# A change to a kernel

A Trainium2 kernel in raw Bass. Each change is traced through the code before it is run; then its result is given, and at the end why.

## The inputs

From the reference program:

~~~python
D_MODEL = 1024
BATCH = 1
SEQ = 512
DEPTH = 1
N_META = 16
BLOCK = 128
META_PAD = BLOCK - N_META
RET_HEADS = 4
RET_DK = D_MODEL // 8
RET_DV = D_MODEL // 4
DIFF_HEADS = 8
DIFF_HD = D_MODEL // 16
DIFF_VD = 2 * DIFF_HD
CONV_WIDTH = D_MODEL
CONV_K = 3
N_BRANCH = 3
BRANCH_W = D_MODEL
D_FF = 4 * D_MODEL
EPS = 1e-6
NEG_INF = -1e30
IN_WIDTHS = (RET_HEADS * RET_DK, RET_HEADS * RET_DK, RET_HEADS * RET_DV, RET_HEADS * RET_DV,
             2 * DIFF_HEADS * DIFF_HD, 2 * DIFF_HEADS * DIFF_HD, DIFF_HEADS * DIFF_VD,
             CONV_WIDTH, CONV_WIDTH, CONV_WIDTH, N_BRANCH * D_MODEL)
D_IN = sum(IN_WIDTHS)
GRID_W = 64
CTX_LEN = 256
N_HEADS_NA = 8
HEAD_DIM_NA = 64
WIN_H = 8
WIN_W = 16
NA_QCOLS = 16
NA_KCOLS = 32
N_HEADS_MLA = 8
MLA_Q_RANK = 768
MLA_KV_RANK = 256
MLA_NOPE_DIM = 64
MLA_ROPE_DIM = 32
MLA_V_DIM = 64
D_FF_2 = 2816
ROPE_BASE = 10000.0
RMS_EPS = 1e-6
ATTN_QBLOCK = 128
N_MOD = 9
HALF_STEP = 0.5
NA_WIDTH = N_HEADS_NA * HEAD_DIM_NA
def setup_inputs(seed=0):
    out = dict(first_inputs(seed))
    for name, value in second_inputs(seed + 1).items():
        if name != "x":
            out[name + "_2"] = value
    return out
def setup_inputs(seed=0):
    import zlib
    import numpy as np
    out = dict(_drawn_inputs(seed))
    spreads = {}
    factors = {'diff_subln_w': 7.076,
     'norm2_w': 3.551,
     'final_norm_w': 2.859,
     'norm_g_2': 5.271,
     'b_gate_2': 5.153,
     'g_q_lora_2': 8.0,
     'g_kv_lora_2': 8.0,
     'rpb_2': 8.0}
    for name, (base, spread) in spreads.items():
        noise = np.random.default_rng([zlib.crc32(name.encode()), seed]).standard_normal(out[name].shape)
        drawn = base * np.exp(spread * noise) if base else spread * noise
        out[name] = jnp.asarray(drawn.astype(out[name].dtype))
    for name, factor in factors.items():
        out[name] = (out[name] * factor).astype(out[name].dtype)
    return out
~~~

## The kernel

This version passes the check below. Parts that the changes do not touch are left out, as marked.

~~~python
import math
from contextlib import ExitStack
import numpy as np
import concourse.bass as bass
from concourse import mybir
F32 = mybir.dt.float32
F32R = mybir.dt.float32r
ALU = mybir.AluOpType
ACT = mybir.ActivationFunctionType
AX = mybir.AxisListType.X
P = 128
D = 1024
KC = D // P
SEQ = 512
META = 16
T1 = META + SEQ
# ... lines 17 to 21 left out
TILES = [(0, META)] + [(META + P * t, P) for t in range(NT)]
RET_H, RET_DK, RET_DV = 4, P, 2 * P
DIFF_H = 8
W_RQ, W_RK, W_RV, W_RG = 0, 512, 1024, 2048
# ... lines 26 to 29 left out
GRID_W, GRID_H = 64, 8
# ... lines 31 to 37 left out
NA_START = [8 * min(max(16 * t - 8, 0), 32) for t in range(NT)]
# ... lines 39 to 42 left out
    at = 0
# ... lines 44 to 49 left out
def shape_constants():
# ... lines 51 to 59 left out
    put("slope8", 8.0 * 2.0 ** -(np.arange(DIFF_H) + 1.0)[None, :])
# ... lines 61 to 63 left out
    for t in (0, 1, 3):
        ws = np.clip(16 * t + b - 8, 0, GRID_W - 16)
        kc = NA_START[t] // GRID_H + a
        kinds.append(np.where((kc >= ws) & (kc < ws + 16), 0.0, NEG))
# ... lines 68 to 86 left out
class Count:
    def __init__(self, base, *terms):
        self.base, self.terms = base, terms
    def __add__(self, n):
        return Count(self.base + n, *self.terms)
    @property
    def slot(self):
        return self.base % 2
    def value(self, add=0):
        v = self.base + add
        for reg, step in self.terms:
            v = reg * step + v
# ... lines 99 to 104 stand in the diff
def val(count):
    return count.value() if isinstance(count, Count) else count
def alone(eng, passed):
    eng.sem_inc(passed, 1)
U_RET = 0
U_BR = [RET_H * 6, RET_H * 6 + 16 + DIFF_H * 3, RET_H * 6 + 32 + DIFF_H * 3 + KC * 3]
U_DIFF = U_BR[0] + 16
# ... lines 112 to 122 left out
G1 = [(0, T1 // 2), (T1 // 2, T1 // 2)]
# ... lines 124 to 126 left out
def build(nc, I, out):
    with ExitStack() as ctx:
# ... lines 129 to 133 left out
        def at(name, off, shape, dt=F32):
            return nc.alloc_sbuf_tensor_at(name, [P] + list(shape), dt, offset=base0 + off)
        top = [0]
        def seq(name, shape, dt=F32):
# ... lines 138 to 154 left out
        PH = top[0]
        def cst(name, lo=0, hi=P):
            a, n = _C[name]
            return const[lo:hi, a:a + n]
# ... lines 159 to 162 left out
        ACT_B = KC * T1 * 4
        X = at("x1", PH, [KC, T1])
        HH = at("h_hi", PH + ACT_B, [KC, T1], F32R)
        HL = at("h_lo", PH + 2 * ACT_B, [KC, T1], F32R)
# ... lines 167 to 169 left out
        SCR = PH + 6 * ACT_B
        tmp = [at(f"tmp{s}", SCR + s * 4 * T1, [T1]) for s in range(2)]
        sqb = [at(f"square{s}", SCR + (2 + s) * 4 * T1, [T1]) for s in range(2)]
        ssq = at("ssq", SCR + 4 * 4 * T1, [T1])
        rstd = at("rstd", SCR + 5 * 4 * T1, [T1])
        S1 = SCR + 6 * 4 * T1
# ... lines 176 to 185 left out
        rY = at("ret_y", o, [5, RET_DV]); o += 4 * 5 * RET_DV
        bst = at("bn_stats", o, [5, 6]); o += 128
        bag = at("bn_aggr", o, [5, 2]); o += 64
        rvar = at("ret_var", o, [5]); o += 32
# ... lines 190 to 197 stand in the diff
        dT = [at(f"diff_pT{s}", o + s * 4 * 5 * P, [5, P]) for s in range(2)]; o += 8 * 5 * P
        dV = at("diff_v", o, [5, P]); o += 20 * P
        dO = at("diff_o", o, [5, P]); o += 20 * P
        dOn = at("diff_on", o, [5, P]); o += 20 * P
# ... lines 202 to 285 left out
        G = [ps(f"unit_acc{s}", 1024) for s in range(2)]
# ... lines 287 to 289 left out
        lo_split = sem("lo_split")
        unit_done = sem("unit_done")
        evicted = [sem(f"evicted{s}") for s in range(2)]
# ... lines 293 to 317 left out
        br_lo = sem("branch_ready")
        mg_add = sem("merged_added"); mg_hi = sem("merged_hi_done")
        d_bias = sem("diff_bias_ready"); d_qk = sem("diff_qk"); d_log = sem("diff_logits"); d_exp = sem("diff_exp")
        d_att = sem("diff_att"); d_tr = sem("diff_tr"); d_at = sem("diff_at"); d_pv = sem("diff_pv")
        d_o = sem("diff_o_out"); d_vt = sem("diff_vt"); d_v = sem("diff_v_ready"); d_ss = sem("diff_ss_ready")
        d_pow = sem("diff_pow"); d_on = sem("diff_on_ready"); d_ot = sem("diff_ot"); d_hi = sem("diff_hi")
# ... lines 324 to 341 left out
        def two(ap, n):
            return ap.rearrange("p (s n) -> p s n", s=2)
        def acc(t, geo, rows=P, lo=0):
            n = geo[0][1]
            if len(geo) == 1:
                return t[lo:rows, 0:n]
            return t[:, :].rearrange("p (s n) -> p s n", s=2)[lo:rows, :, 0:n]
# ... lines 349 to 353 left out
        def landed(eng, v):
            eng.wait_ge(raw_landed[v.slot], val(Count(16 * (v.base // 2) + 16, *((r, 8 * st) for r, st in v.terms))))
# ... lines 356 to 360 left out
        def _(sp):
# ... lines 362 to 376 left out
            def load(u, src, kc, n):
                if u.terms or u.base >= 2:
                    sp.wait_ge(lo_split, val(u + (-1)))
                if u.terms:
                    alone(sp, sp_passed)
                sp.dma_start(raw[u.slot][:, 0:kc, 0:n], src.rearrange("(k p) n -> p k n", p=P)).then_inc(
# ... lines 383 to 394 left out
            def ret_cols(h, k):
                c, step = ((W_RQ, P), (W_RK, P), (W_RV, 256), (W_RV + P, 256), (W_RG, 256), (W_RG + P, 256))[k]
# ... lines 397 to 440 left out
            def load_swiglu(base, w1, w3, w2):
                with sp.Fori(0, 2) as part:
                    with sp.Fori(0, 8) as n:
                        for e, w in enumerate((w1, w3)):
                            load(Count(base + e, (part, 24), (n, 2)), cols(w, part * D + n * P), KC, P)
                    with sp.Fori(0, 4) as i:
                        for e in range(2):
                            load(Count(base + 16 + e, (part, 24), (i, 2)),
                                 I[w2][0, bass.ds(part * D, D), bass.ds(i * 256 + e * P, P)], KC, P)
                with sp.Fori(0, 6) as n:
                    for e, w in enumerate((w1, w3)):
                        load(Count(base + 48 + e, (n, 2)), cols(w, n * P + 2 * D), KC, P)
                with sp.Fori(0, 4) as i:
                    for e in range(2):
                        load(Count(base + 60 + e, (i, 2)),
# ... lines 456 to 463 left out
            with sp.Fori(0, 2) as i:
                for e in range(2):
                    for k, c in enumerate((W_QA, W_KA, W_VA)):
# ... lines 467 to 487 left out
                sp.dma_start(grid[16 * t:16 * t + 16, :, :], orow[t % 2][:, :]).then_inc(o_st[t % 2], 16)
            for s in range(2):
                sp.wait_ge(o_st[s], 32)
        @block.tensor
# ... lines 492 to 509 stand in the diff
                pe.wait_ge(nrm_add, NSQ[norms[0]])
                for j, (a, m) in enumerate(geo):
                    last = pe.matmul(A[0][:, 512 * j:512 * j + m], ones, src[:, a:a + m], start=True, stop=True)
                last.then_inc(nrm_sum, 1)
# ... lines 514 to 520 left out
            for c in range(KC):
                if c >= 2:
                    pe.wait_ge(xT_out, val(c - 1))
                for t, (q0, n) in enumerate(TILES):
                    dst = A[c % 2][:, 512:512 + n] if t == 0 else A[c % 2][:, P * (t - 1):P * t]
                    last = tr(dst, xt[t][0:n, P * c:P * (c + 1)], n)
                last.then_inc(xT_done, 1)
            sum_squares(ssq, G1)
            def retention(h):
                u = Count(U_RET, (h, 6))
                for k in range(3):
                    unit(u + k, HH, HL, G1, ready=(ap_lo, 0) if k == 0 else None)
                for s in range(2):
                    pe.wait_ge(evicted[s], val(u.turns() + 2))
                for c, (q0, n) in enumerate(TILES):
# ... lines 536 to 543 left out
                unit(u + 3, HH, HL, G1)
                for s in range(2):
                    pe.wait_ge(evicted[s], val(u.turns() + 3))
                pe.wait_ge(r_st, val(Count(5, (h, 5))))
                for half in range(2):
                    for t, (q0, n) in reversed(list(enumerate(TILES))):
                        a = (t - 1) * RET_DV + half * P
                        dst = A[1][0:n, half * P:half * P + P] if t == 0 else A[0][:, a:a + P]
                        last = tr(dst, rvT[half][:, q0:q0 + n])
                last.then_inc(r_vt, 1)
                unit(u + 4, HH, HL, G1)
                pe.wait_ge(r_v, val(Count(1, (h, 1))))
                for t, (q0, n) in reversed(list(enumerate(TILES))):
                    dst = A[1][0:n, 0:RET_DV] if t == 0 else A[0][:, (t - 1) * RET_DV:t * RET_DV]
                    for c in range(t, -1, -1):
                        k0, kn = TILES[c]
                        a = ST_AT[c] + q0 - k0
                        last = pe.matmul(dst, rST[0:kn, a:a + n], rV[0:kn, c, :], start=(c == t), stop=(c == 0))
                last.then_inc(r_pv, 1)
                unit(u + 5, HH, HL, G1)
                pe.wait_ge(r_y, val(Count(1, (h, 1))))
                for half in range(2):
                    for t, (q0, n) in reversed(list(enumerate(TILES))):
# ... lines 567 to 570 left out
                retention(h)
            def merge(r):
                with pe.Fori(0, KC) as n:
                    u = Count(U_BR[r], (n, 2))
# ... lines 575 to 585 stand in the diff
                    for m in range(2):
                        r = slice(64 * m, 64 * m + 64)
                        last = pe.matmul(A[0][0:n, 512 * m:512 * m + min(w, 512)], dq[r, q0:q0 + n],
                                         dk[r, 0:min(w, 512)], start=True, stop=True)
                    if w > 512:
                        for m in range(2):
                            r = slice(64 * m, 64 * m + 64)
                            last = pe.matmul(A[1][0:n, 512 * m:512 * m + w - 512], dq[r, q0:q0 + n],
                                             dk[r, 512:w], start=True, stop=True)
# ... lines 595 to 603 stand in the diff
                    for c in range(t, 0, -1):
                        tr(A[1][:, 512 + P * (c - 1):512 + P * (c - 1) + n],
                           p[0:n, TILES[c][0]:TILES[c][0] + P], n)
# ... lines 607 to 615 stand in the diff
                        kn = TILES[c][1]
# ... lines 617 to 657 stand in the diff
                    unit(Count(U_CONV + k, (i, 6)), HH, HL, G1)
            merge(2)
            def ada_unit(a):
                pe.wait_ge(ada_landed[a.slot], val(Count(16 * (a.base // 2) + 16, *((r, 8 * st) for r, st in a.terms))))
                dst = A[1][:, bass.ds(a.value() * 2 + 512, 2)]
                for k in range(KC):
                    last = pe.matmul(dst, araw[a.slot][:, k, :], silu_c[:, k, :], start=(k == 0), stop=(k == KC - 1))
                last.then_inc(ada_used, 1)
            pe.wait_ge(cols_act, 1)
            for n in range(KC):
                unit(Count(U_OUT + n), MH, ML, G1, ready=(m_lo, 0))
                ada_unit(Count(n))
            sum_squares(ssq, G1)
            with pe.Fori(0, FF1 // D) as part:
                with pe.Fori(0, 4) as i:
                    for e in range(2):
                        unit(Count(U_FF + e, (part, 16), (i, 2)), HH, HL, G1, ready=(ap_lo, KC))
                        ada_unit(Count(8 + e, (part, 16), (i, 2)))
                with pe.Fori(0, 4) as i:
                    for e in range(2):
                        u = Count(U_FF + 8 + e, (part, 16), (i, 2))
                        pe.wait_ge(ff_lo, val(Count(8, (part, 8))))
                        unit(u, BH, BL, G1)
                        ada_unit(Count(16 + e, (part, 16), (i, 2)))
            sum_squares(ssq, G1)
# ... lines 683 to 692 left out
            def swiglu(base, geo, ap0, f0):
                with pe.Fori(0, 2) as part:
                    with pe.Fori(0, 8) as n:
                        for e in range(2):
                            unit(Count(base + e, (part, 24), (n, 2)), H2H, H2L, geo,
                                 ready=(ap_lo, ap0) if e == 0 else None)
                    with pe.Fori(0, 4) as i:
                        for e in range(2):
                            pe.wait_ge(ff_lo, val(Count(f0 + 8, (part, 8))))
                            unit(Count(base + 16 + e, (part, 24), (i, 2)), UH2, UL2, geo)
# ... lines 703 to 712 left out
            def na_pair(p, u):
                for k in range(3):
                    unit(u + k, H2H, H2L, GL if k == 0 else G2, ready=(ap_lo, 3 * KC) if k == 0 else None)
                for k in range(3):
                    pe.wait_ge(evicted[(u + k).slot], val((u + k).turns() + 2))
# ... lines 718 to 728 left out
                def qk(s):
                    e, t = divmod(s, NT)
                    if s >= 2:
                        pe.wait_ge(n_exp, val(at_(s - 1)))
                    r = slice(64 * e, 64 * e + 64)
                    a = CTX + NA_START[t]
                    q = nq[r, P * t:P * t + P]
                    b = 512 * (s % 2)
                    pe.matmul(A[0][:, b:b + 256], q, nk[r, a:a + 256], start=True, stop=True)
                    pe.matmul(A[0][:, b + 256:b + 512], q, nk[r, 0:CTX], start=True, stop=True).then_inc(n_qk, 1)
# ... lines 739 to 785 left out
            def mla_head(h):
                u = Count(U_MLA, (h, 2))
                unit(u, CQH, CQL, GS, kc=6, n=QK)
                pe.wait_ge(evicted[u.slot], val(u.turns() + 2))
                pe.matmul(A[1][0:QK, 0:SEQ], cst("rot", 0, QK), mq[0:QK, :], start=True, stop=True).then_inc(k_rot, 1)
                unit(u + 1, CKH, CKL, G2, kc=2)
                pe.wait_ge(evicted[(u + 1).slot], val((u + 1).turns() + 2))
# ... lines 793 to 797 left out
                def qk(t):
                    if t:
                        pe.wait_ge(k_exp, val(Count(t, (h, 4))))
                    for a, m in ((0, 512), (512, T2 - 512)):
                        last = pe.matmul(A[0][:, a:a + m], mq[0:QK, P * t:P * t + P], mk[0:QK, a:a + m],
                                         start=True, stop=True)
                    last.then_inc(k_qk, 1)
# ... lines 805 to 866 left out
        def _(act):
            for s in range(2):
                act.sem_inc(evicted[s], 1)
            def split(v):
                act.drain()
                landed(act, v)
                if v.terms or v.base >= 2:
                    act.wait_ge(unit_done, val(v + (-1)))
                act.activation(wh[v.slot][:, :, :], raw[v.slot][:, :, :], ACT.Copy).then_inc(hi_split, 1)
            def done(u):
                act.drain()
                act.wait_ge(unit_done, val(u + 1))
# ... lines 879 to 884 left out
            def root(dst, geo, features):
# ... lines 886 to 890 left out
                act.activation(like(dst[:, n0:n1], geo), acc(A[0], geo), ACT.Sqrt, bias=eps_col,
                               scale=1.0 / features).then_inc(nrm_root, 1)
            def hi_part(dst, src):
                nap[0] += 1
                act.wait_ge(ap_tmp, nap[0])
                act.activation(dst, src, ACT.Copy).then_inc(ap_hi, 1)
# ... lines 897 to 906 left out
            root(rstd, G1, D)
            for c in range(KC):
                hi_part(HH[:, c, :], tmp[c % 2][:, :])
            with act.Fori(0, RET_H) as h:
                u = Count(U_RET, (h, 6))
                for k, dst in enumerate((rq, rk, rvT[0], rvT[1])):
                    done(u + k)
                    act.activation(two(dst[:, :], T1 // 2), acc(G[k % 2], G1), ACT.Copy).then_inc(evicted[k % 2], 1)
                    split(u + k + 2)
                act.wait_ge(r_vt, val(Count(1, (h, 1))))
                act.activation(rV[:, 1:5, :], A[0][:, :].rearrange("p (t n) -> p t n", t=4), ACT.Copy)
                act.activation(rV[0:META, 0, :], A[1][0:META, 0:RET_DV], ACT.Copy).then_inc(r_v, 1)
                for k in (4, 5):
                    done(u + k)
                    act.activation(two(rg[k - 4][:, :], T1 // 2), acc(G[k % 2], G1), ACT.Silu).then_inc(
                        evicted[k % 2], 1)
                    split(u + k + 2)
                for half in range(2):
                    act.wait_ge(r_tmp, val(Count(half + 1, (h, 2))))
                    act.activation(BH[:, bass.ds(h * 2 + half, 1), :], tmp[half][:, :].unsqueeze(1),
                                   ACT.Copy).then_inc(r_hi, 1)
            def merge(r):
                with act.Fori(0, KC) as n:
                    u = Count(U_BR[r], (n, 2))
                    done(u)
                    act.wait_ge(evicted[(u + -1).slot], val((u + -1).turns() + 2))
                    act.activation(two(sg[0][:, :], T1 // 2), acc(G[u.slot], G1), ACT.Sigmoid).then_inc(
                        evicted[u.slot], 1)
                    split(u + 2)
                    split(u + 3)
                    if r == 2:
# ... lines 938 to 946 stand in the diff
                    act.wait_ge(d_log, val(cnt(5 - t)))
                    for m in range(2):
                        p = dL[t % 2][m][0:n, 0:q0 + n]
                        last = act.activation(p, p, ACT.Exp, bias=dnb[0:n, t % 2, m:m + 1], scale=0.125,
                                              accum_out=dsum[0:n, t % 2, m:m + 1])
                    last.then_inc(d_exp, 1)
                def copy_pT(t):
                    q0, n = TILES[t]
                    act.drain()
                    act.wait_ge(d_tr, val(cnt(5 - t)))
                    last = act.activation(dT[t % 2][0:META, 0, 0:n], meta_pT(t, n), ACT.Copy)
                    if t:
                        last = act.activation(dT[t % 2][:, 1:t + 1, :],
                                              A[1][:, 512:512 + P * t].rearrange("p (c n) -> p c n", n=P), ACT.Copy)
                    last.then_inc(d_at, 1)
                def out_o(t):
                    q0, n = TILES[t]
                    act.drain()
                    act.wait_ge(d_pv, val(cnt(5 - t)))
                    act.activation(dO[0:n, t, :], A[1][0:n, 256:384], ACT.Copy)
                    act.activation(dsq[0:n, :], A[1][0:n, 256:384], ACT.Square,
                                   accum_out=dss[0:n, t:t + 1]).then_inc(d_o, 1)
                head = i * 2 + e
# ... lines 970 to 989 stand in the diff
                copy_pT(3)
                exps(1)
# ... lines 992 to 1011 stand in the diff
                    u = Count(U_CONV + 3 * e, (i, 6))
                    for k, dst in enumerate((cb, cc)):
                        s = (u + k).slot
                        done(u + k)
                        act.activation(two(dst[:, :], T1 // 2), acc(G[s], G1), ACT.Copy).then_inc(evicted[s], 1)
# ... lines 1017 to 1019 left out
                    act.activation(BH[:, bass.ds(i * 2 + e, 1), :], cy[:, :].unsqueeze(1), ACT.Copy).then_inc(c_hi, 1)
            merge(2)
            for n in range(KC):
                u = Count(U_OUT + n)
                split(u + 2)
                act.wait_ge(evicted[u.slot], val(u.turns() + 2))
                square(X[:, n, :], sqb, T1)
            root(rstd, G1, D)
            for c in range(KC):
                hi_part(HH[:, c, :], tmp[c % 2][:, :])
            with act.Fori(0, FF1 // D) as part:
                with act.Fori(0, 4) as i:
                    for e in range(2):
                        u = Count(U_FF + e, (part, 16), (i, 2))
                        done(u)
                        act.activation(two(sqb[0][:, :], T1 // 2), acc(G[u.slot], G1), ACT.Relu).then_inc(ff_r, 1)
                        split(u + 2)
                        act.wait_ge(evicted[u.slot], val(u.turns() + 2))
                        act.activation(BH[:, bass.ds(i * 2 + e, 1), :], sqb[1][:, :].unsqueeze(1),
                                       ACT.Copy).then_inc(ff_hi, 1)
                with act.Fori(0, 4) as i:
                    for e in range(2):
                        split(Count(U_FF + 10 + e, (part, 16), (i, 2)))
            for s in range(2):
                u = Count(U_FA - 2 + s)
                act.wait_ge(evicted[u.slot], val(u.turns() + 2))
# ... lines 1046 to 1048 left out
            root(rstd, G1, D)
            def squares2(src, n0, ready):
                act.drain()
                act.wait_ge(ap_lo, nap[0])
                for c in range(KC):
                    ready(c)
# ... lines 1055 to 1072 left out
            def swiglu(base, geo, n0, f0, final):
                g0 = geo[0][0]
                def up(u, n):
                    done(u)
                    act.activation(like(tm2[0][:, n0:T2], geo), acc(G[u.slot], geo), ACT.Silu).then_inc(
# ... lines 1078 to 1080 left out
                    act.wait_ge(evicted[(u + 1).slot], val((u + 1).turns() + 2))
                    act.activation(UH2[:, bass.ds(n, 1), n0:T2], tm2[1][:, n0:T2].unsqueeze(1),
                                   ACT.Copy).then_inc(ff_hi, 1)
# ... lines 1084 to 1096 left out
                for u in last_two:
                    act.wait_ge(evicted[u.slot], val(u.turns() + 2))
# ... lines 1099 to 1104 left out
            with act.Fori(0, 2) as i:
                for p in range(2):
                    u = Count(U_NA + 3 * p, (i, 6))
                    for k, (dst, geo) in enumerate(((nq, GL), (nk, G2), (nvT, G2))):
                        s = (u + k).slot
                        done(u + k)
                        act.activation(like(dst[:, :], geo), acc(G[s], geo), ACT.Copy).then_inc(evicted[s], 1)
# ... lines 1112 to 1120 left out
            for c in range(4):
                act.wait_ge(n_ot, c + 1)
                act.activation(NA_OH[:, c, :], A[c % 2][:, 0:SEQ], ACT.Copy).then_inc(n_hi, 1)
# ... lines 1124 to 1126 left out
            for k in range(2):
                u = Count(U_LORA + k)
                done(u)
                act.activation(two(ckvT[:, k, :], T2 // 2), acc(G[u.slot], G2), ACT.Copy).then_inc(evicted[u.slot], 1)
# ... lines 1131 to 1135 left out
            act.activation(two(mkr[:, :], T2 // 2)[0:QK], acc(G[u.slot], G2, QK), ACT.Copy).then_inc(evicted[u.slot], 1)
# ... lines 1137 to 1141 left out
            for k in range(6):
                u = Count(U_LORA + 3 + k)
                done(u)
                act.activation(cqT[:, k, :], acc(G[u.slot], GS), ACT.Copy).then_inc(evicted[u.slot], 1)
# ... lines 1146 to 1152 left out
            with act.Fori(0, 8) as h:
                u = Count(U_MLA, (h, 2))
                done(u)
                act.activation(mq[0:QK, :], acc(G[u.slot], GS, QK), ACT.Copy).then_inc(evicted[u.slot], 1)
# ... lines 1157 to 1160 left out
                act.activation(two(mvT[:, :], T2 // 2)[NOPE:P], acc(G[s], G2, P, NOPE), ACT.Copy).then_inc(evicted[s], 1)
                split(u + 3)
                def exps(t):
                    b = t % 2
                    act.drain()
                    act.wait_ge(k_log, val(Count(t + 1, (h, 4))))
                    act.activation(mP[b][:, :], A[0][:, 0:T2], ACT.Exp, bias=mst[:, b, 1:2], scale=QK ** -0.5,
                                   accum_out=mst[:, b, 2:3]).then_inc(k_exp, 1)
                exps(0)
                for t in range(NT):
# ... lines 1171 to 1174 left out
                    act.activation(mT[b][:, 0:4, :], A[1][:, 0:512].rearrange("p (c n) -> p c n", n=P),
                                   ACT.Copy).then_inc(k_at, 1)
            for c in range(4):
                act.wait_ge(k_ot, c + 1)
                act.activation(ML_OH[:, c, :], A[c % 2][:, 0:SEQ], ACT.Copy).then_inc(k_hi, 1)
            with act.Fori(0, KC) as n:
# ... lines 1181 to 1189 left out
                act.activation(MH2[:, bass.ds(n, 1), :], tm2[0][:, 0:SEQ].unsqueeze(1), ACT.Copy).then_inc(mg_hi, 1)
            with act.Fori(0, 4) as i:
                for e in range(2):
                    u = Count(U_OUT2 + e, (i, 2))
                    done(u)
                    act.activation(Y2[:, bass.ds(i * 2 + e, 1), CTX:T2], acc(G[u.slot], GS).unsqueeze(1),
                                   ACT.Copy).then_inc(evicted[u.slot], 1)
# ... lines 1197 to 1207 left out
        def _(pool):
# ... lines 1209 to 1212 left out
            with pool.Fori(0, DIFF_H) as h:
                pool.wait_ge(d_ss, val(Count(1, (h, 1))))
                pool.tensor_tensor(dpow[:, :], dss2[:, :], minus_half[:, 0:5], ALU.pow).then_inc(d_pow, 1)
# ... lines 1216 to 1229 left out
        def _(dve):
            def split(v):
                dve.wait_ge(hi_split, val(v + 1))
                s = v.slot
                dve.tensor_tensor(wl[s][:, :, :], raw[s][:, :, :], wh[s][:, :, :].bitcast(F32),
                                  ALU.subtract).then_inc(lo_split, 1)
            def done(u):
                dve.drain()
                dve.wait_ge(unit_done, val(u + 1))
            nsq, nroot, nap = [0], [0], [0]
            def add_square(dst, buf, n, first):
# ... lines 1241 to 1244 left out
                if first:
                    dve.tensor_copy(dst, b).then_inc(nrm_add, 1)
                else:
                    dve.tensor_tensor(dst, dst, b, ALU.add).then_inc(nrm_add, 1)
# ... lines 1249 to 1254 left out
            def scaled(chunks, bufs, hi, lo, scale):
                n0 = nap[0]
                def low(c):
                    dve.wait_ge(ap_hi, n0 + c + 1)
                    dve.tensor_tensor(lo(c), bufs(c), hi(c).bitcast(F32), ALU.subtract).then_inc(ap_lo, 1)
# ... lines 1260 to 1296 left out
            with dve.Fori(0, RET_H) as h:
# ... lines 1298 to 1312 left out
                for t, (q0, n) in enumerate(TILES):
                    dve.bn_stats(bst[0:n, t, :], head_psum(t, n))
                dve.drain()
                for t, (q0, n) in enumerate(TILES):
# ... lines 1317 to 1321 left out
                for t, (q0, n) in enumerate(TILES):
# ... lines 1323 to 1333 left out
                for half in range(2):
                    dve.wait_ge(r_hi, val(Count(half + 1, (h, 2))))
                    dve.tensor_tensor(BL[:, bass.ds(h * 2 + half, 1), :], tmp[half][:, :].unsqueeze(1),
                                      BH[:, bass.ds(h * 2 + half, 1), :].bitcast(F32), ALU.subtract).then_inc(br_lo, 1)
                dve.drain()
            def merge(r):
                with dve.Fori(0, KC) as n:
                    u = Count(U_BR[r], (n, 2))
                    split(u + 2)
                    done(u + 1)
                    s = (u + 1).slot
                    g = two(sg[0][:, :], T1 // 2)
                    mg = MG[:, bass.ds(n, 1), :]
                    if r == 0:
                        dve.tensor_tensor(mg.rearrange("p a (s n) -> p (a s) n", s=2), acc(G[s], G1), g,
                                          ALU.mult).then_inc(evicted[s], 1)
                    else:
                        dve.tensor_tensor(two(tmp[0][:, :], T1 // 2), acc(G[s], G1), g, ALU.mult).then_inc(evicted[s], 1)
# ... lines 1352 to 1355 left out
                    split(u + 3)
                    if r == 2:
                        dve.drain()
                        dve.wait_ge(mg_hi, val(Count(1, (n, 1))))
# ... lines 1360 to 1368 stand in the diff
                    r0 = T1 - P - q0
# ... lines 1370 to 1376 stand in the diff
                        dve.tensor_tensor_reduce(dL[b][m][0:n, 0:w1], A[0][0:n, 512 * m:512 * m + w1],
                                                 dR[0:n, r0:r0 + w1], 1.0, 3 * NEG * 1e7, ALU.add, ALU.max,
                                                 dmax[0:n, 0, m:m + 1])
                    if w > 512:
                        dve.drain()
                        for m in range(2):
                            dve.tensor_tensor_reduce(dL[b][m][0:n, 512:w], A[1][0:n, 512 * m:512 * m + w - 512],
                                                     dR[0:n, r0 + 512:r0 + w], 1.0, dmax[0:n, 0, m:m + 1],
                                                     ALU.add, ALU.max, dmax[0:n, 1, m:m + 1])
                    dve.drain()
                    dve.tensor_scalar(dnb[0:n, b, :], dmax[0:n, 1 if w > 512 else 0, :], -0.125, None,
                                      ALU.mult).then_inc(d_log, 1)
                def combine(t):
                    q0, n = TILES[t]
                    w, b = q0 + n, t % 2
                    dve.drain()
                    dve.wait_ge(d_exp, val(cnt(5 - t)))
                    dve.reciprocal(drc[0:n, b, :], dsum[0:n, b, :])
                    dve.drain()
                    dve.tensor_scalar(dlr[0:n, b, :], drc[0:n, b, 1:2], small[0:n, 1:2], None, ALU.mult)
                    dve.drain()
                    p0, p1 = dL[b][0][0:n, 0:w], dL[b][1][0:n, 0:w]
                    dve.tensor_scalar(p1, p1, dlr[0:n, b, 0:1], None, ALU.mult)
                    dve.drain()
# ... lines 1401 to 1435 stand in the diff
                    u = Count(U_CONV + 3 * e, (i, 6))
                    split(u + 2)
                    split(u + 3)
                    done(u + 2)
                    s = (u + 2).slot
                    dve.tensor_tensor(two(cu[:, :], T1 // 2), acc(G[s], G1), two(cc[:, :], T1 // 2),
# ... lines 1442 to 1457 left out
                    dve.tensor_tensor(BL[:, c, :], cy[:, :].unsqueeze(1), BH[:, c, :].bitcast(F32),
                                      ALU.subtract).then_inc(br_lo, 1)
            merge(2)
            for n in range(KC):
                u = Count(U_OUT + n)
                done(u)
                x = two(X[:, n, :], T1 // 2)
                dve.tensor_tensor(x, acc(G[u.slot], G1), x, ALU.add).then_inc(evicted[u.slot], 1)
# ... lines 1466 to 1470 left out
            scaled(KC, lambda c: tmp[c % 2][:, :], lambda c: HH[:, c, :], lambda c: HL[:, c, :], weighted(8))
            with dve.Fori(0, FF1 // D) as part:
                with dve.Fori(0, 4) as i:
                    for e in range(2):
                        u = Count(U_FF + e, (part, 16), (i, 2))
                        dve.drain()
                        dve.wait_ge(ff_r, val(Count(1 + e, (part, 8), (i, 2))))
                        dve.scalar_tensor_tensor(out=two(sqb[1][:, :], T1 // 2), in0=acc(G[u.slot], G1), scalar=0.0,
                                                 in1=two(sqb[0][:, :], T1 // 2), op0=ALU.max,
# ... lines 1480 to 1482 left out
                        dve.wait_ge(ff_hi, val(Count(1 + e, (part, 8), (i, 2))))
# ... lines 1484 to 1486 left out
                with dve.Fori(0, 4) as i:
                    for e in range(2):
# ... lines 1489 to 1491 left out
                        dve.tensor_tensor(x, acc(G[u.slot], G1), x, ALU.add).then_inc(evicted[u.slot], 1)
# ... lines 1493 to 1539 left out
            def swiglu(base, geo, n0, f0, final, shift):
                def up(u, n, fcount):
# ... lines 1542 to 1544 left out
                    dve.wait_ge(evicted[u.slot], val(u.turns() + 2))
# ... lines 1546 to 1599 left out
            with dve.Fori(0, 2) as i:
                for p in range(2):
# ... lines 1602 to 1613 left out
                    def cnt(k):
                        return Count(k + 8 * p, (i, 16))
                    def logits(s):
                        e, t = divmod(s, NT)
                        b = s % 2
                        kind = (0, 1, 1, 2)[t]
                        dve.drain()
                        if t == 0:
                            dve.wait_ge(n_bias, val(Count(2 * p + e + 1, (i, 4))))
                        dve.wait_ge(n_qk, val(cnt(s + 1)))
                        alone(dve, dve_passed)
                        dve.tensor_tensor_reduce(nP[b][:, 0:256], A[0][:, 512 * b:512 * b + 256],
                                                 nBs[e][:, kind, :],
                                                 1.0, 3 * NEG * 1e7, ALU.add, ALU.max, nst[:, b, 0:1])
                        dve.tensor_reduce(nst[:, b, 1:2], A[0][:, 512 * b + 256:512 * b + 512], AX, ALU.max)
                        dve.drain()
                        dve.tensor_tensor(nst[:, b, 2:3], nst[:, b, 0:1], nst[:, b, 1:2], ALU.max)
                        dve.drain()
                        dve.tensor_scalar(nst[:, b, 3:4], nst[:, b, 2:3], -0.125, None, ALU.mult).then_inc(n_log, 1)
                    def copy_pT(s):
                        b = s % 2
                        dve.wait_ge(n_tr, val(cnt(s + 1)))
# ... lines 1636 to 1641 left out
                    def out_o(s):
                        e, t = divmod(s, NT)
                        dve.wait_ge(n_pv, val(cnt(s + 1)))
# ... lines 1645 to 1726 left out
            with dve.Fori(0, KC) as n:
                u = Count(U_GATE, (n, 4))
                for k in range(2):
# ... lines 1730 to 1733 left out
                    dve.wait_ge(evicted[v.slot], val(v.turns() + 2))
                    dve.tensor_tensor(tm2[k][:, 0:SEQ], acc(G[s], GS), sgl[k][:, :], ALU.mult).then_inc(evicted[s], 1)
# ... lines 1736 to 1782 left out
~~~

## The check

Each version is built for the chip and then run in the instruction-level simulator with its race detector on. The run must end, and the outputs must be finite and agree with the reference within bounds. A version can fail by a data race, a semaphore race, a deadlock, NaN or inf, wrong values, a read of memory that it has not written, or a refusal by the build. The simulator fills memory that was never written with NaN and refuses most reads of bytes that still belong to an earlier tile.

## Change 1, to the kernel above

~~~diff
--- before.py
+++ after.py
@@ -99,6 +99,8 @@
         return v
     def turns(self):
         return Count(self.base // 2, *((reg, step // 2) for reg, step in self.terms))
+def turn(i, base, step):
+    return Count(base + i * step) if isinstance(i, int) else Count(base, (i, step))
 def flat(ap, n):
     names = " ".join(f"d{i}" for i in range(len(ap.shape)))
     return ap.rearrange(f"{names} -> ({names})").rearrange("(r n) -> r n", n=n)
@@ -190,8 +192,8 @@
         rpow = at("ret_rstd", o, [5]); o += 32
         SCR_USED = o
         o = S1
-        dq = at("diff_q", o, [T1]); o += 4 * T1
-        dk = at("diff_k", o, [T1]); o += 4 * T1
+        dqs = [at("diff_q0", o, [T1]), at("diff_q1", SCR + 2 * 4 * T1, [T1])]; o += 4 * T1
+        dks = [at("diff_k0", o, [T1]), at("diff_k1", SCR + 3 * 4 * T1, [T1])]; o += 4 * T1
         dvT = at("diff_vT", o, [T1]); o += 4 * T1
         dR = at("diff_bias", o, [T1]); o += 4 * T1
         dL = [[at(f"diff_p{s}{m}", o + (2 * s + m) * 4 * T1, [T1]) for m in range(2)] for s in range(2)]; o += 16 * T1
@@ -492,18 +494,21 @@
         def _(pe):
             def tr(dst, src, k=P, k0=0):
                 return pe.transpose(dst, src, ident[k0:k0 + k, k0:k0 + k])
-            def unit(u, hi, lo, geo, kc=KC, n=P, ready=None):
-                pe.wait_ge(lo_split, val(u + 1))
-                pe.wait_ge(evicted[u.slot], val(u.turns() + 1))
+            def unit(u, hi, lo, geo, kc=KC, n=P, ready=None, part=None):
+                k0, k1 = part or (0, kc)
+                if k0 == 0:
+                    pe.wait_ge(lo_split, val(u + 1))
+                    pe.wait_ge(evicted[u.slot], val(u.turns() + 1))
                 s = u.slot
-                for k in range(kc):
+                for k in range(k0, k1):
                     if ready is not None:
                         pe.wait_ge(ready[0], ready[1] + k + 1)
                     for i, (w, x) in enumerate(((wh, hi), (wh, lo), (wl, hi))):
                         for j, (a, m) in enumerate(geo):
                             last = pe.matmul(G[s][0:n, 512 * j:512 * j + m], w[s][:, k, 0:n], x[:, k, a:a + m],
                                              start=(k == 0 and i == 0), stop=(k == kc - 1 and i == 2))
-                last.then_inc(unit_done, 1)
+                if k1 == kc:
+                    last.then_inc(unit_done, 1)
             norms = [0]
             def sum_squares(src, geo):
                 norms[0] += 1
@@ -575,11 +580,18 @@
                     unit(u, HH, HL, G1)
                     unit(u + 1, BH, BL, G1, ready=(br_lo, KC * r))
             merge(0)
-            def diff_head(h, u):
+            def diff_head(i, e, more):
+                u = turn(i, U_DIFF + 3 * e, 6)
+                dq, dk = dqs[e], dks[e]
+                def fill(k, k0, k1):
+                    if more:
+                        unit(u + 3 + k, HH, HL, G1, part=(k0, k1))
+                def cnt(k):
+                    return turn(i, k + 5 * e, 10)
                 def qk(t):
                     q0, n = TILES[t]
                     if t < 4:
-                        pe.wait_ge(d_log, val(Count(4 - t, (h[0], 5 * h[1])) + 5 * h[2]))
+                        pe.wait_ge(d_log, val(cnt(4 - t)))
                     w = q0 + n
                     if t == 0:
                         alone(pe, pe_passed)
@@ -595,9 +607,9 @@
                     last.then_inc(d_qk, 1)
                 def transpose_p(t):
                     q0, n = TILES[t]
-                    pe.wait_ge(d_att, val(Count(5 - t, (h[0], 5 * h[1])) + 5 * h[2]))
+                    pe.wait_ge(d_att, val(cnt(5 - t)))
                     if t < 4:
-                        pe.wait_ge(d_at, val(Count(4 - t, (h[0], 5 * h[1])) + 5 * h[2]))
+                        pe.wait_ge(d_at, val(cnt(4 - t)))
                     p = dL[t % 2][0]
                     if t == 0:
                         alone(pe, pe_passed)
@@ -607,9 +619,9 @@
                     tr(meta_pT(t, n), p[0:n, 0:META], n).then_inc(d_tr, 1)
                 def pv(t):
                     q0, n = TILES[t]
-                    pe.wait_ge(d_at, val(Count(5 - t, (h[0], 5 * h[1])) + 5 * h[2]))
+                    pe.wait_ge(d_at, val(cnt(5 - t)))
                     if t < 4:
-                        pe.wait_ge(d_o, val(Count(4 - t, (h[0], 5 * h[1])) + 5 * h[2]))
+                        pe.wait_ge(d_o, val(cnt(4 - t)))
                     if t == 0:
                         alone(pe, pe_passed)
                     for c in range(t, -1, -1):
@@ -617,41 +629,51 @@
                         last = pe.matmul(A[1][0:n, 256:384], dT[t % 2][0:kn, c, 0:n], dV[0:kn, c, :],
                                          start=(c == t), stop=(c == 0))
                     last.then_inc(d_pv, 1)
-                unit(u, HH, HL, G1)
-                unit(u + 1, HH, HL, G1)
                 for k in range(2):
                     pe.wait_ge(evicted[(u + k).slot], val((u + k).turns() + 2))
-                pe.wait_ge(br_lo, val(Count(KC + h[2], (h[0], h[1]))))
+                pe.wait_ge(br_lo, val(turn(i, KC + e, 2)))
                 qk(4)
-                unit(u + 2, HH, HL, G1)
-                qk(3)
                 pe.wait_ge(evicted[u.slot], val((u + 2).turns() + 2))
                 for t, (q0, n) in reversed(list(enumerate(TILES))):
                     dst = A[1][0:n, P:2 * P] if t == 0 else A[1][:, 512 + P * (t - 1):512 + P * t]
                     last = tr(dst, dvT[:, q0:q0 + n])
                 last.then_inc(d_vt, 1)
-                pe.wait_ge(d_v, val(Count(1 + h[2], (h[0], h[1]))))
+                fill(0, 0, 4)
+                qk(3)
+                fill(0, 4, 8)
+                pe.wait_ge(d_v, val(turn(i, 1 + e, 2)))
                 transpose_p(4)
                 qk(2)
+                fill(1, 0, 3)
                 pv(4)
                 transpose_p(3)
                 qk(1)
+                fill(1, 3, 6)
                 pv(3)
                 transpose_p(2)
                 qk(0)
+                fill(1, 6, 8)
                 pv(2)
                 transpose_p(1)
+                fill(2, 0, 1)
                 pv(1)
                 transpose_p(0)
+                fill(2, 1, 2)
                 pv(0)
-                pe.wait_ge(d_on, val(Count(1 + h[2], (h[0], h[1]))))
+                fill(2, 2, 6)
+                pe.wait_ge(d_on, val(turn(i, 1 + e, 2)))
                 for t, (q0, n) in reversed(list(enumerate(TILES))):
                     dst = A[1][:, 0:n] if t == 0 else A[0][:, P * (t - 1):P * t]
                     last = tr(dst, dOn[0:n, t, :], n)
                 last.then_inc(d_ot, 1)
-            with pe.Fori(0, DIFF_H // 2) as i:
+                fill(2, 6, 8)
+            for k in range(3):
+                unit(Count(U_DIFF + k), HH, HL, G1)
+            with pe.Fori(0, DIFF_H // 2 - 1) as i:
                 for e in range(2):
-                    diff_head((i, 2, e), Count(U_DIFF + 3 * e, (i, 6)))
+                    diff_head(i, e, True)
+            for e in range(2):
+                diff_head(DIFF_H // 2 - 1, e, e == 0)
             merge(1)
             with pe.Fori(0, KC // 2) as i:
                 for k in range(6):
@@ -938,9 +960,19 @@
                         act.wait_ge(mg_add, val(Count(1, (n, 1))))
                         act.activation(MH[:, bass.ds(n, 1), :], MG[:, bass.ds(n, 1), :], ACT.Copy).then_inc(mg_hi, 1)
             merge(0)
-            def diff_head(i, e, u):
+            def diff_project(u, k, e):
+                v = u + k
+                done(v)
+                act.activation(two((dqs[e], dks[e], dvT)[k][:, :], T1 // 2), acc(G[v.slot], G1),
+                               ACT.Copy).then_inc(evicted[v.slot], 1)
+                split(v + 2)
+            def diff_head(i, e, more):
+                u = turn(i, U_DIFF + 3 * e, 6)
                 def cnt(k):
-                    return Count(k + 5 * e, (i, 10))
+                    return turn(i, k + 5 * e, 10)
+                def next_head(k):
+                    if more:
+                        diff_project(u + 3, k, 1 - e)
                 def exps(t):
                     q0, n = TILES[t]
                     act.drain()
@@ -970,20 +1002,14 @@
                 act.drain()
                 act.activation(dR[:, :], rel[:, :], ACT.Copy,
                                scale=cst("slope8")[:, bass.ds(head, 1)]).then_inc(d_bias, 1)
-                for k, dst in enumerate((dq, dk, dvT)):
-                    s = (u + k).slot
-                    done(u + k)
-                    act.activation(two(dst[:, :], T1 // 2), acc(G[s], G1), ACT.Copy).then_inc(evicted[s], 1)
-                    if k < 2:
-                        split(u + k + 2)
                 exps(4)
-                split(u + 4)
-                exps(3)
                 act.drain()
-                act.wait_ge(d_vt, val(Count(1 + e, (i, 2))))
+                act.wait_ge(d_vt, val(turn(i, 1 + e, 2)))
                 act.activation(dV[0:META, 0, :], A[1][0:META, P:2 * P], ACT.Copy)
                 act.activation(dV[:, 1:5, :], A[1][:, 512:1024].rearrange("p (c n) -> p c n", n=P),
                                ACT.Copy).then_inc(d_v, 1)
+                exps(3)
+                next_head(0)
                 copy_pT(4)
                 exps(2)
                 out_o(4)
@@ -992,20 +1018,26 @@
                 out_o(3)
                 copy_pT(2)
                 exps(0)
+                next_head(1)
                 out_o(2)
                 copy_pT(1)
                 out_o(1)
                 copy_pT(0)
                 out_o(0)
-                act.wait_ge(d_ot, val(Count(1 + e, (i, 2))))
+                act.wait_ge(d_ot, val(turn(i, 1 + e, 2)))
                 act.activation(BH[:, bass.ds(head, 1), META:T1], A[0][:, 0:SEQ].unsqueeze(1), ACT.Copy,
                                scale=small[:, 0:1])
                 act.activation(BH[:, bass.ds(head, 1), 0:META], A[1][:, 0:META].unsqueeze(1), ACT.Copy,
                                scale=small[:, 0:1]).then_inc(d_hi, 1)
+                next_head(2)
             act.wait_ge(rel_in, 16)
-            with act.Fori(0, DIFF_H // 2) as i:
+            for k in range(3):
+                diff_project(Count(U_DIFF), k, 0)
+            with act.Fori(0, DIFF_H // 2 - 1) as i:
                 for e in range(2):
-                    diff_head(i, e, Count(U_DIFF + 3 * e, (i, 6)))
+                    diff_head(i, e, True)
+            for e in range(2):
+                diff_head(DIFF_H // 2 - 1, e, e == 0)
             merge(1)
             with act.Fori(0, KC // 2) as i:
                 for e in range(2):
@@ -1360,9 +1392,10 @@
                         dve.tensor_tensor(ML[:, bass.ds(n, 1), :], mg, MH[:, bass.ds(n, 1), :].bitcast(F32),
                                           ALU.subtract).then_inc(m_lo, 1)
             merge(0)
-            def diff_head(i, e, u):
+            def diff_head(i, e, more):
+                u = turn(i, U_DIFF + 3 * e, 6)
                 def cnt(k):
-                    return Count(k + 5 * e, (i, 10))
+                    return turn(i, k + 5 * e, 10)
                 def logits(t):
                     q0, n = TILES[t]
                     w, b = q0 + n, t % 2
@@ -1370,7 +1403,7 @@
                     w1 = min(w, 512)
                     dve.drain()
                     if t == 4:
-                        dve.wait_ge(d_bias, val(Count(1 + e, (i, 2))))
+                        dve.wait_ge(d_bias, val(turn(i, 1 + e, 2)))
                     dve.wait_ge(d_qk, val(cnt(5 - t)))
                     alone(dve, dve_passed)
                     for m in range(2):
@@ -1401,35 +1434,36 @@
                     dve.scalar_tensor_tensor(out=p0, in0=p0, scalar=drc[0:n, b, 0:1], in1=p1, op0=ALU.mult,
                                              op1=ALU.subtract).then_inc(d_att, 1)
                 head = i * 2 + e
-                split(u + 2)
-                split(u + 3)
-                logits(4)
-                combine(4)
-                split(u + 4)
-                logits(3)
-                combine(3)
-                for t in (2, 1, 0):
+                for t in (4, 3, 2, 1, 0):
                     logits(t)
                     combine(t)
+                    if more and t in (3, 0):
+                        split(u + (5 if t == 3 else 6))
                 dve.drain()
                 dve.wait_ge(d_o, val(cnt(5)))
                 dve.tensor_scalar(dss2[:, :], dss[:, :], 1.0 / P, EPS, ALU.mult, ALU.add).then_inc(d_ss, 1)
-                dve.wait_ge(d_pow, val(Count(1 + e, (i, 2))))
+                dve.wait_ge(d_pow, val(turn(i, 1 + e, 2)))
                 dve.tensor_tensor(dOn[:, :, :], dO[:, :, :], dpow[:, :].unsqueeze(2).to_broadcast([P, 5, P]),
                                   ALU.mult).then_inc(d_on, 1)
-                dve.wait_ge(d_hi, val(Count(1 + e, (i, 2))))
+                dve.wait_ge(d_hi, val(turn(i, 1 + e, 2)))
                 c = bass.ds(head, 1)
                 dve.scalar_tensor_tensor(out=BL[:, c, META:T1], in0=A[0][:, 0:SEQ].unsqueeze(1), scalar=small[:, 0:1],
                                          in1=BH[:, c, META:T1].bitcast(F32), op0=ALU.mult, op1=ALU.subtract)
                 dve.scalar_tensor_tensor(out=BL[:, c, 0:META], in0=A[1][:, 0:META].unsqueeze(1), scalar=small[:, 0:1],
                                          in1=BH[:, c, 0:META].bitcast(F32), op0=ALU.mult,
                                          op1=ALU.subtract).then_inc(br_lo, 1)
+                if more:
+                    split(u + 7)
             dve.drain()
             dve.memset(dO[:, :, :], 0.0)
             dve.memset(dss[:, :], 1.0)
-            with dve.Fori(0, DIFF_H // 2) as i:
+            for k in range(3):
+                split(Count(U_DIFF + 2 + k))
+            with dve.Fori(0, DIFF_H // 2 - 1) as i:
                 for e in range(2):
-                    diff_head(i, e, Count(U_DIFF + 3 * e, (i, 6)))
+                    diff_head(i, e, True)
+            for e in range(2):
+                diff_head(DIFF_H // 2 - 1, e, e == 0)
             merge(1)
             with dve.Fori(0, KC // 2) as i:
                 for e in range(2):
~~~

### Trace

1. The diff, hunk by hunk.
 - `turn` returns a `Count` for an int or a loop register.
 - `dq`/`dk` become pairs `dqs`/`dks`. The second copies sit at SCR+2·4·T1 and SCR+3·4·T1, the bytes of `sqb[0]` and `sqb[1]`.
 - PE `unit` gains `part`, with its waits only at k0 == 0 and its increment only at k1 == kc.
 - PE `diff_head` drops its own three projections, moves the dvT transposes in front of `qk(3)`, and spreads the next head's units as `fill`. A prologue of three units and a peeled last pair are added.
 - ACT gains `diff_project` and `next_head`, and the dV copy moves before `exps(3)`.
 - DVE moves its splits to after combine(3), after combine(0) and to the head's end, plus three in a prologue.
 - Semaphores touched include lo_split, hi_split, unit_done, evicted, d_log, d_vt, d_v, br_lo. PSUM touched: A[0], A[1], G.

2. Unit numbering. U_BR[0] = 24, U_DIFF = 40, and U_BR[1] = 24+16+24 = 64. Merge 0 ends with n=7, u=38, splits 40 and 41. The ACT prologue projects 40, 41, 42 and splits 42, 43, 44; the DVE prologue splits `U_DIFF + 2 + k`, the same three. Head 0 (u=40) projects 43, 44, 45 and ACT splits 45, 46, 47; DVE splits u+5, u+6, u+7, also 45, 46, 47. A middle head (i=1, e=1, u=49) projects 52..54 and splits 54..56 on both engines. Head 6 (i=3, e=0, u=58) projects 61..63 and splits 63, 64, 65. Head 7 does nothing more, and merge 1 starts at 64 with 64 and 65 split. The counts agree, and `turn(3, 40, 6)` = 58 keeps slot parity 0.

3. Can the new interleaving deadlock? For head 0, `fill(0,0,4)` is unit 43, needing lo_split ≥ 44 (the prologue gives 45) and evicted[1] ≥ 22 (given by the eviction of 41). Unit 44 needs lo_split ≥ 45 and evicted[0] ≥ 23, given by the eviction of 42. Unit 45 needs lo_split ≥ 46, which is DVE's split(45) after combine(3). That needs ACT's split(45) in `next_head(0)`, which follows exps(3) and unit 43. PE issues `fill(0,4,8)` before its wait on d_v, so unit 43 finishes. Evicted[1] ≥ 23 comes from `next_head(0)`. `next_head(1)` follows exps(0), whose qk(0) precedes `fill(1,6,8)` on PE, and neither waits on out_o(2). `next_head(2)` waits for unit 45, ended by `fill(2,6,8)` after d_ot. No cycle is found in the printed waits.

4. Do the split units disturb PSUM groups? Units accumulate in G[0] and G[1], and the head's products go to A[0] and A[1], separate tensors. `start` is set only at k == 0 and i == 0, so a later part does not clear its bank's bits. That is sound.

5. Reuse of `dqs[1]`/`dks[1]`. ACT writes them over `sqb`, used by the early norm and next after merge 2. Head 0's writes follow merge 0, which uses sg; the address of sg is left out. The first read is head 1's qk(4), behind evicted waits for u and u+1. For head 1, u=43: `evicted[1] ≥ 21+2` and `evicted[0] ≥ 22+2`, exactly the evictions of 43 and 44. The names and producers match.

6. Reuse of dvT. `next_head(2)` overwrites it after `d_ot`, later on PE than the dvT transposes of the current head. The next head's transposes wait `evicted[u.slot] ≥ (u+2).turns()+2`: for u=40, 23, the eviction of 42. This closes.

7. The moved transposes. What does A[1] hold when they issue? TILES[4] = (400, 128), so in `qk(4)` w = 528, and `if w > 512` is taken. The lines `A[1][0:n, 512 * m:512 * m + w - 512]` write A[1] columns 0:16 for m=0 and 512:528 for m=1. DVE's logits(4) reads them back: `dve.tensor_tensor_reduce(dL[b][m][0:n, 512:w], A[1][0:n, 512 * m:512 * m + w - 512], ...)`, behind `d_qk`, and signals only at the end with `d_log`.

8. Next on PE is the evicted wait and then `dst = A[1][0:n, P:2 * P] if t == 0 else A[1][:, 512 + P * (t - 1):512 + P * t]`. For t=1 this is A[1] columns 512:640, covering 512:528. For t=0 it is columns 128:256, in the bank of columns 0:16. t=4, 3, 2 write the rest of the second bank.

9. Does any wait order DVE's read before these writes? In the old text `qk(3)` came first, and it carried `pe.wait_ge(d_log, ...)` with 4−3 = 1, which is logits(4) finished. In the new text `qk(3)` stands after `last.then_inc(d_vt, 1)` and `fill(0, 0, 4)`. The only wait between `qk(4)` and the transposes is on evicted. That is an ACT increment, made for unit 42 in the prologue or by `next_head(2)` in the previous head; it says nothing about logits(4). The `br_lo` wait precedes `qk(4)` and concerns the previous head. So PE may write 512:528 while DVE has not read it.

10. Could timing hide this? DVE must first drain, wait for d_bias and d_qk, process two 512-column reductions, drain again, and only then read A[1]. PE needs just five transposes, with the evicted wait met early for later heads. The Trainium skill's PSUM page also names a TensorE write beside a VectorE access to one bank and quadrant as a collision, and the banks coincide here for both m. If the overwrite lands first, m=1's last 16 logits are dvT values, so values would be wrong too; the unordered pair is the earlier symptom under a race detector.

11. Remaining places. ACT's dV copy before exps(3) waits d_vt, and transpose_p(4) waits d_v before writing A[1] again. `qk(3)` has w = 400 and writes only A[0], behind d_log. The line defining `meta_pT` is left out, and its use keeps its order. On DVE, combine(4) no longer has split(u+4) after it; that split now occurs in the previous head. No second fault appears.

12. Weighing: counts, evictions and buffer pairs hold, and no operand is newly illegal. The fault is the dvT transposes on PE writing A[1][:, 512:640], and A[1]'s first bank, with no order against DVE's logits(4) reading A[1][:, 0:16] and A[1][:, 512:528]. It recurs in each of the eight heads and does not depend on a rare schedule. The forecast is a data race on PSUM between PE and DVE in the first diff head, ahead of any comparison of values.

Verdict before the run: it fails with a data race (chance of passing: 4 in 100).

### Result

The version failed with a data race.

~~~text
PsumBankConflict: PSUM bank conflict (core 0): DVE READ(aux1) and the earlier PE WRITE(aux1) both use PSUM bank 6, partitions 0-31, and nothing orders them: the earlier instruction is PE instruction #2282 and engine DVE is only synchronized with PE instructions through #2277.
Prior Instruction I-1905 :  PE Matmult out=[dt.float32@aux1_set+128:[[1024, 16], [1, 128]]] in=[dt.float32@const_55_set:[[481, 128], [1, 128]], dt.float32@diff_vT_99_set:[[528, 128], [1, 16]]] start_tensor_calc=True stop_tensor_calc=True is_transpose=True tile_size=(128, 32) tile_position=(0, 0)  update:S[diff_vt]++1
Current Instruction I-8844 : DVE TENSOR_TENSOR_REDUCE_ADD_MAX out=[dt.float32@diff_p00_101_set+512:[[528, 128], [1, 16]], dt.float32@diff_max_111_set+2:[[4, 128], [1, 1]]] in=[dt.float32@aux1_set:[[1024, 128], [1, 16]], dt.float32@diff_bias_100_set+512:[[528, 128], [1, 16]], dt.float32@diff_max_111_set:[[4, 128], [1, 1]], 1] isa_opcode=174 verify=True op_name=TENSOR_TENSOR_REDUCE_ADD_MAX rd1_en=True subdim=0 shape=CustomDveShape.TTSS imm2=0.0 row=1 perf_max=0 stateful=False 
~~~

## Trying a fix

Step 9 found it. PE #2282, I-1905, is the t=0 transpose into `A[1][0:n, P:2 * P]`; DVE I-8844 is the m=0 tail read in `logits(4)`. Five transposes follow #2277, likely the last `qk(4)` matmul. They need `d_log` at `cnt(1)` first.

~~~diff
--- before.py
+++ after.py
@@ -635,4 +635,5 @@
                 qk(4)
                 pe.wait_ge(evicted[u.slot], val((u + 2).turns() + 2))
+                pe.wait_ge(d_log, val(cnt(1)))
                 for t, (q0, n) in reversed(list(enumerate(TILES))):
                     dst = A[1][0:n, P:2 * P] if t == 0 else A[1][:, 512 + P * (t - 1):512 + P * t]
~~~

The wait covers both bank reads of `logits(4)`, because `d_log` rises after them, and its count is the one `qk(3)` already uses. It cannot deadlock: `logits(4)` needs only `d_bias` and `qk(4)`, both issued without `d_vt`. Order, counts and new allocations stay as before. The remaining risk is a hidden second fault around the split units, the omitted `meta_pT` or the reused square buffers; the printed waits appear to cover these. Chance of passing: 87 in 100.

The patched version passed the check.

The pass confirms that one `d_log` wait orders the transposes behind `logits(4)`, and the run ended without a deadlock, as the try had argued; the patched version was not run on a chip. The patch cures the fault. It gives up the overlap of `fill(0, 0, 4)` with `logits(4)`, since PE now waits for `d_log` before the transposes and before that fill behind them. Placing the wait after that fill, with the transposes behind it, would be another cure.

## Why change 1 failed

The deciding rule, from the Trainium skill's PSUM page, is that TensorE and VectorE must be kept apart per bank and quadrant, whichever columns they touch. Before the change, the `d_log` wait inside `qk(3)` protected the transposes that followed it. The same page reports `PSUM_COLLISION` and wrong reads, so a chip is exposed too (not run), besides possible overwritten logits.

The trace in hindsight. Steps 7 to 9 decided it. Step 8 also placed columns 128:256 in the bank of columns 0:16, which is the conflict that was reported. Recounted: units 40 to 65, the `evicted` values 22, 23 and 24, and w = 528 all hold. Step 11's "previous head" does not cover head 0, whose split(u+4), 44, is made in the prologue. Step 9 makes the same slip about `br_lo`: for head 0 the count is KC = 8, which the four retention heads supply at two each; this does not touch its conclusion, since that wait stands before `qk(4)`. Step 10's timing argument was an estimate, and the run stopped at the m = 0 read, before the m = 1 logits were read. The pass of the patched version supports steps 3, 5 and 6 in the simulator, because it keeps the unit splitting, the second `dq`/`dk` copies and the early projections. Step 11 left `meta_pT` open because its line is left out; the result does not blame it.

To carry over. When a PE block is moved ahead of a product, list the waits inside that product's helper and ask which buffers they also guarded. Compare the moved writes by PSUM bank and quadrant, not only by column, with reads of the preceding product.
